# A change to a kernel

A Trainium2 kernel in raw Bass. Each change is traced through the code before it is run; then its result is given, and at the end why.

## The inputs

From the reference program:

~~~python
D_MODEL = 1024
BATCH = 1
SEQ = 256
DEPTH = 2
N_EVEN = (DEPTH + 1) // 2
N_ODD = DEPTH // 2
RMS_EPS = 1e-6
GDN_HEADS = 4
GDN_DK = 128
GDN_DV = 128
GDN_CONV = 4
GDN_CHUNK = 64
GDN_QK = GDN_HEADS * GDN_DK
GDN_VD = GDN_HEADS * GDN_DV
GDN_SPLITS = (GDN_QK, GDN_QK, GDN_VD, GDN_VD, GDN_HEADS, GDN_HEADS)
GDN_COLS = sum(GDN_SPLITS)
RWKV_HEADS = 8
RWKV_HEAD = 64
RWKV_DIM = RWKV_HEADS * RWKV_HEAD
DECAY_LORA = 32
AAA_LORA = 32
MV_LORA = 32
GATE_LORA = 96
RWKV_LN_EPS = 64e-5
RWKV_SPLITS = (RWKV_DIM, RWKV_DIM, RWKV_DIM, DECAY_LORA, AAA_LORA, GATE_LORA)
RWKV_COLS = sum(RWKV_SPLITS)
EV_COLS = GDN_COLS + RWKV_COLS
MIX_WIDTH_EVEN = GDN_VD + RWKV_DIM
DIL_PATTERNS = ((128, 1), (512, 4), (2048, 16))
N_DIL_GROUPS = len(DIL_PATTERNS)
DIL_HEADS = 8
DIL_HEAD_DIM = 64
DIL_WIDTH = DIL_HEADS * DIL_HEAD_DIM
DIL_QKV = N_DIL_GROUPS * DIL_WIDTH
OD_COLS = 3 * DIL_QKV
ATT_BLOCK = 128
ROPE_THETA = 10000.0
N_GROUPS = 4
EXPERTS_PER_GROUP = 4
EXPERT_FF = 256
~~~

The reference program's inputs, by name, type and shape:

~~~text
x: float32 [1, 256, 1024]
positions: int32 [1, 256]
ev_norm: float32 [1, 1024]
ev_w_in: float32 [1, 1024, 3752]
rwkv_vres_down: float32 [0, 1024, 32]
ev_w_out: float32 [1, 1024, 1024]
gdn_conv_w: float32 [1, 4, 1536]
gdn_A_log: float32 [1, 4]
gdn_dt_bias: float32 [1, 4]
gdn_norm: float32 [1, 128]
rwkv_mu: float32 [1, 1696]
rwkv_w0: float32 [1, 512]
rwkv_w2: float32 [1, 32, 512]
rwkv_a0: float32 [1, 512]
rwkv_a2: float32 [1, 32, 512]
rwkv_g2: float32 [1, 96, 512]
rwkv_k_k: float32 [1, 512]
rwkv_k_a: float32 [1, 512]
rwkv_r_k: float32 [1, 8, 64]
rwkv_ln_w: float32 [1, 512]
rwkv_ln_b: float32 [1, 512]
rwkv_vres_mu: float32 [0, 32]
rwkv_v0: float32 [0, 512]
rwkv_v2: float32 [0, 32, 512]
od_norm: float32 [1, 1024]
od_w_in: float32 [1, 1024, 4608]
od_w_out: float32 [1, 512, 1024]
ffn_norm: float32 [2, 1024]
moe_w_group: float32 [2, 1024, 4]
moe_w_expert: float32 [2, 4, 1024, 4]
moe_w1: float32 [2, 16, 1024, 256]
moe_w3: float32 [2, 16, 1024, 256]
moe_w2: float32 [2, 16, 256, 1024]
final_norm: float32 [1024]
~~~

## The kernel

This version passes the check below. Parts that the changes do not touch are left out, as marked.

~~~python
from contextlib import ExitStack
import numpy as np
import concourse.bass as bass
from concourse import mybir
P = 128
F32 = mybir.dt.float32
F32R = mybir.dt.float32r
I32 = mybir.dt.int32
U32 = mybir.dt.uint32
ALU = mybir.AluOpType
ACT = mybir.ActivationFunctionType
AX = mybir.AxisListType
ADD, SUB, MUL, MAX, EQ = ALU.add, ALU.subtract, ALU.mult, ALU.max, ALU.is_equal
SMALL_DMAS = 16
D = 1024
S = 256
NT = S // P
# ... lines 18 to 100 left out
class Stream:
    SLOTS = 3
    def __init__(self, plan):
        self.plan = plan
        self.units = []
        self.low_by = []
        self.sems = {}
    def add(self, loads, release, low_by):
        self.units.append((loads, release))
        self.low_by.append(low_by)
    def slot(self, g):
        return g % self.SLOTS
    def landed(self, g):
        count = sum(16 * len(self.units[k][0]) for k in range(g + 1) if k % self.SLOTS == g % self.SLOTS)
        return self.sems["landed"][g % self.SLOTS], count
    def high(self, g):
        return self.sems["high"], g + 1
    def low(self, g):
        return self.sems["low_" + self.low_by[g]], self.low_by[:g + 1].count(self.low_by[g])
    def released(self, g):
        release = self.units[g][1]
        if release in ("used", "h_made", "y_made"):
            return self.sems[release], sum(1 for u in self.units[:g + 1] if u[1] == release)
        return self.sems["made"], self.plan.made(release)
def trunk(nc, x, positions, ev_norm, ev_w_in, ev_w_out, gdn_conv_w, gdn_A_log, gdn_dt_bias, gdn_norm, rwkv_mu,
          rwkv_w0, rwkv_w2, rwkv_a0, rwkv_a2, rwkv_g2, rwkv_k_k, rwkv_k_a, rwkv_r_k, rwkv_ln_w, rwkv_ln_b,
          od_norm, od_w_in, od_w_out, ffn_norm, moe_w_group, moe_w_expert, moe_w1, moe_w3, moe_w2, final_norm,
          const_mats, attn_masks, out):
# ... lines 129 to 132 left out
    def sem(name):
        return ctx.enter_context(nc.semaphore(name))
    consts = sb("consts", [P, const_mats.shape[1]])
    def const(name):
        a, w = CP[name]
        return consts[:, a:a + w]
    ident = const("ident")
    ones = sb("ones", [P, P])
    X = sb("X", [P, NT, D])
# ... lines 142 to 144 left out
    raw = sb("raw", [P, Stream.SLOTS, 1024])
    wh = sb("wh", [P, Stream.SLOTS, 1024], F32R)
    wl = sb("wl", [P, Stream.SLOTS, 1024], F32R)
# ... lines 148 to 194 left out
    fshift = w_(16384, 1024).rearrange("p (t n) -> p t n", t=RT)
    wsb = w_(16384, 512)
    un = w_(16896, 512)
    state_r = w_(17408, 512).rearrange("p (t n) -> p t n", t=RT)
    vnew = w_(17920, 512)
    r1 = w_(26112, 512)
    state_g = w_(26624, 512).rearrange("p (h n) -> p h n", h=GH)
    tmpd = w_(27136, 512)
    ycat = w_(8192, 2048).rearrange("p (t n) -> p t n", t=NT)
    lnw, lnb = KQ[:, :, 0, 0, :], KQ[:, :, 0, 1, :]
    g2sb = AR[0:LORA_G, :, 0, 0, :]
    vb = w_(23552, 1024).rearrange("p (t n) -> p t n", t=NT)
    qkv = w_(0, 2 * 4608).rearrange("p (t n) -> p t n", t=NT)
    qkT = w_(9216, 6144).rearrange("p (i n) -> p i n", n=S)
    masks = w_(15360, 1152)
    probs = w_(16512, 768 * AB).rearrange("p (b n) -> p b n", b=AB)
    pT, scs = [w_(a, 768 * 2).rearrange("p (b n) -> p b n", b=2) for a in (18816, 24960)]
    q_odd = [hn[:, n // 4, S * (n % 4):S * (n % 4) + S] for n in range(8)] + [w_(26496 + S * n, S) for n in range(4)]
    rtmp = w_(21120, 2048).rearrange("p (b s n) -> p b s n", b=2, s=2)
    trig = w_(23168, 512)
    arow = w_(23680, 1024).rearrange("p (t n) -> p t n", t=NT)
    moes = w_(26112, 512).rearrange("p (t n) -> p t n", t=NT)
    moeg = w_(26624, 512).rearrange("p (t n) -> p t n", t=NT)
    sm = {}
    at = GC0 = 0
    for name, n in (("ssq", 2), ("rstd", 2), ("ab", 16), ("beta", 8), ("gx", 8), ("ga", 8), ("gg", 8), ("gc", 8),
                    ("glast", 8), ("egc", 8), ("kd", 8), ("fs", 4), ("bonus", 16), ("stat", 8), ("var", 24),
                    ("logits", 40), ("gm", 2), ("unused", 1), ("gt", 8), ("gt2", 2), ("goh", 8), ("ge", 8), ("gs", 2), ("pg", 2),
                    ("sel", 8), ("v1", 2), ("v2", 2), ("oh1", 8), ("oh2", 8), ("s2", 8), ("dv", 2), ("i1", 2),
                    ("i2", 2), ("inn", 8), ("gates", 32), ("posf", 2), ("mx", AB), ("nmx", AB), ("den", AB), ("rden", AB), ("eal", 4), ("mark", 2)):
        sm[name] = small[:, at:at + n]
        GC0 = at if name == "gc" else GC0
        at += n
    assert at <= 512
    sm["gc2"] = small[:, GC0:GC0 + 16]
    gates = sm["gates"].rearrange("p (t e) -> p t e", t=NT)
# ... lines 231 to 238 stand in the diff
    first_sums = sem("first_sums")
    d_late, half_done = sem("d_late"), sem("half_done")
    ones_set, pads_set, m4_zero = sem("ones_set"), sem("pads_set"), sem("m4_zero")
    router_split_h, router_split = sem("router_split_h"), sem("router_split")
    rms_ready, hn_ready = sem("rms_ready"), sem("hn_ready")
    mixl_ready, lorain_ready, sgate_ready = sem("mixl_ready"), sem("lorain_ready"), sem("sgate_ready")
    kksq_ready, rkr_ready, cols_ready, decay_in, decay_out = (sem("kksq_ready"), sem("rkr_ready"), sem("cols_ready"),
                                                               sem("decay_in"), sem("decay_out"))
    fv_ready, convv_ready, conv_done, silu_in, silu_exp = (sem("fv_ready"), sem("convv_ready"), sem("conv_done"),
                                                           sem("silu_in"), sem("silu_exp"))
    conv_silu, rden_ready, beta_done = sem("conv_silu"), sem("rden_ready"), sem("beta_done")
    gsq_ready, kq_ready = sem("gsq_ready"), sem("kq_ready")
    gate_in, gate_exp, g_ready, ug_ready, dt_in, dt_exp, gc_exp = (sem("gate_in"), sem("gate_exp"), sem("g_ready"),
                                                                   sem("ug_ready"), sem("dt_in"), sem("dt_exp"),
                                                                   sem("gc_exp"))
    one_head, terms_ready = sem("one_head"), sem("terms_ready")
    inverse_ready, gated_ready = sem("inverse_ready"), sem("gated_ready")
    var_ready, deviation_ready = sem("var_ready"), sem("deviation_ready")
    r1_ready, z_exp, ycat_ready = sem("r1_ready"), sem("z_exp"), sem("ycat_ready")
    x_ready = sem("x_ready")
    route_in, route_exp, gates_ready = sem("route_in"), sem("route_exp"), sem("gates_ready")
    kknorm_done, kqnorm_done, gT_high, gT_low = sem("kknorm_done"), sem("kqnorm_done"), sem("gT_high"), sem("gT_low")
    columns_low = sem("columns_low")
    h_made, silu_done, g_made, gT_made, gT_copied, y_made = (sem("h_made"), sem("silu_done"), sem("g_made"),
                                                             sem("gT_made"), sem("gT_copied"), sem("y_made"))
    q_zeros = sem("q_zeros")
    trig_in, trig_done, rope_ready, roped = sem("trig_in"), sem("trig_done"), sem("rope_ready"), sem("roped")
    scores_ready, probs_ready, out_ready = sem("scores_ready"), sem("probs_ready"), sem("out_ready")
    plan = PsumPlan({"act": act_read, "dve": dve_read})
    def plan_norm(tag):
        for n in range(4):
            plan.add(f"{tag}nt{n}", "dve")
    def plan_router(tag):
        plan.segment(6, norm=4)
        plan.add(f"{tag}rt", "dve")
        plan.add(f"{tag}rl", "dve")
        plan.segment()
    FORM = [("i0", k) for k in range(8, 12)]
    for k in range(9):
# ... lines 278 to 285 stand in the diff
                 ("gk0", "act"), ("gk1", "act"), ("gq0", "act"), ("gq1", "act"), ("vt0", "act"), ("vt1", "act"),
                 ("gv0", "act"), ("gv1", "act"), ("bon", "dve"), ("z0", "act"), ("z1", "act"),
                 ("kt0", "act"), ("bt0", "act"), ("gc", "dve"), ("gb0", "dve"), ("gb1", "dve"),
                 ("gss0", "act"), ("gss1", "act"), ("gss2", "act"), ("gss3", "act"), ("gkt", "dve"), ("ga0", "dve"), ("ga1", "dve"), ("ga2", "dve"),
                 ("ga3", "dve"), ("gvt0", "act"), ("gvt1", "act")):
        plan.add(n, e)
    for kind, q in FORM:
        plan.add(f"{kind}{q}" if kind == "m" else f"i0_{q}", "dve")
    for n, (l, g) in enumerate(INV0):
        if n == 0:
            plan.add(f"i1_{l}_{g}", "dve")
        if n + 1 < len(INV0):
            l1, g1 = INV0[n + 1]
            plan.add(f"i1_{l1}_{g1}", "dve")
        plan.add(f"i2_{l}_{g}", "dve")
        if n and INV0[n - 1][0] < LEVELS - 1:
            plan.add("tr_%d_%d" % INV0[n - 1], "act")
    for n, e in (("w0", "act"), ("gz0", "dve"), ("u0", "act"), ("gs1", "act"), ("st", "dve"), ("y0", "act"),
                 ("gp1", "dve"), ("go0", "act"), ("w1", "act"), ("gz1", "dve"), ("u1", "act"), ("go1", "act"),
                 ("gos", "dve"), ("y1", "act"), ("lg0", "dve"), ("lg1", "dve")):
        plan.add(n, e)
    for n in range(4):
        plan.add(f"yt{n}", "dve")
    for t in range(NT):
        for half in range(2):
            plan.add(f"op{t}{half}", "dve")
    plan_norm("b")
    plan_router("b")
    plan_norm("c")
    for s in range(9):
        for t in range(NT):
            plan.add(f"s{s}{t}", "dve" if s < 6 else "act")
        if 1 <= s <= 6:
            for t in range(NT):
                plan.add(f"qt{s - 1}{t}", "act")
    HT_ = [(h, t) for h in range(AH) for t in range(NT)]
    def plan_scores(h, t):
# ... lines 323 to 340 left out
    plan_norm("d")
    plan_router("d")
    stream = Stream(plan)
    stream.sems = {"landed": landed, "high": high, "low_pool": low_pool, "low_dve": low_dve, "used": used,
# ... lines 345 to 349 left out
    def unit_cols(loads, release, low_by):
        stream.add([(("cols", a, n), src) for a, n, src in loads], release, low_by)
# ... lines 352 to 354 left out
    def add_strip(src, c0, last, low_by, pool_first=0):
        for j in range(4):
            stream.add([(("chunks", 0, 512), src[:, 2 * j:2 * j + 2, c0:c0 + 512])], last if j == 3 else "used",
                       "pool" if j < pool_first else low_by)
    def add_rows(src, n, last, low_by):
        for c in range(n):
            stream.add([(("row", 0, D), src[:, c, :])], last if c == n - 1 else "used", low_by)
# ... lines 362 to 364 left out
    def down_load(layer, e, k):
        return [(("row", 0, D), expert(moe_w2, layer, e).rearrange("(k p) n -> p k n", p=P)[:, k, :])]
    def expert(w, layer, e):
        return w[layer, e] if isinstance(e, int) else w[layer, bass.ds(e, 1)].rearrange("o a b -> (o a) b")
    def add_moe(layer):
        first = len(stream.units)
        for e in range(NE + 1):
            if e < NE:
                for u in range(4):
                    stream.add(hidden_loads(layer, e, u), "h_made" if u == 3 else "used",
                               "pool" if e == 0 and u < Stream.SLOTS else "dve")
            if e:
                for k in range(2):
                    stream.add(down_load(layer, e - 1, k), "y_made" if k else "used", "dve")
        return first
    unit_cols([(0, 64, ev_k[:, :, C_LORA:C_LORA + 64]), (64, 8, ev_k[:, :, C_AB:C_AB + 8]), (72, 56, ev_k[:, :, 0:56])],
              "loraA", "pool")
    unit_cols([(0, 96, ev_k[:, :, C_LORA + 64:C_LORA + 160]), (96, 32, ev_k[:, :, 0:32])], "loraB", "pool")
    U_K = len(stream.units)
    for c0, names in ((C_RK, "k"), (C_R, "r"), (C_RV, "v"), (C_K, "gk"), (C_Q, "gq"), (C_V, "gv")):
        add_tiles(c0, (f"{names}0", f"{names}1"))
    U_Z = len(stream.units)
    add_strip(ev_k, C_Z, "z1", "pool")
    U_EVO = len(stream.units)
    add_rows(evo_k, KC, "op11", "pool")
    MOE = [add_moe(0)]
    U_OD = len(stream.units)
    for n in range(9):
        add_strip(od_k, 512 * n, f"s{n}1", "dve", Stream.SLOTS if n == 0 else 0)
    U_ODO = len(stream.units)
    add_rows(odo_k, 4, "ao11", "dve")
    MOE.append(add_moe(1))
    def view(buf, g, kind):
        flat = buf[:, stream.slot(g), :]
        if kind == "cols":
            return flat.rearrange("p (c n) -> p c n", c=KC)
        return flat.rearrange("p (c n) -> p c n", c=2) if kind == "chunks" else flat
    LANDED_PER_STEP = [16 * (len(stream.units[MOE[0] + 4 + u][0]) + len(stream.units[MOE[0] + 7 + u][0]))
                       for u in range(3)]
    RELEASED_PER_STEP = {"used": 4, "h_made": 1, "y_made": 1}
    def step_unit(layer, e, u):
        return MOE[layer] + 4 + 6 * (e - 1) + u
    block = ctx.enter_context(nc.Block())
    @block.sync
# ... lines 409 to 418 stand in the diff
                (P_A0, rwkv_a0.rearrange("o (t p) -> (o t) p", p=P), 4),
                (P_KK, rwkv_k_k.rearrange("o (t p) -> (o t) p", p=P), 4),
                (P_KA, rwkv_k_a.rearrange("o (t p) -> (o t) p", p=P), 4),
                (P_RK, rwkv_r_k[0].rearrange("(t h) d -> t (h d)", h=2), 4)]
        sp.wait_ge(pads_set, 1)
        for r, src, n in rows:
# ... lines 425 to 440 stand in the diff
                      (gab[:, 0, :], gdn_A_log[0].partition_broadcast(P)),
                      (gab[:, 1, :], gdn_dt_bias[0].partition_broadcast(P)),
                      (possb[:, :], positions[0].rearrange("(t p) -> p t", p=P))]
        for l in range(2):
            small_dmas.append((router[:, l, :, 0:NG], moe_w_group[l].rearrange("(p c) g -> p c g", c=KC)))
            for g in range(NG):
                small_dmas.append((router[:, l, :, NG + 4 * g:NG + 4 * g + 4],
                                   moe_w_expert[l, g].rearrange("(p c) e -> p c e", c=KC)))
        assert len(small_dmas) == SMALL_DMAS
        for dst, src in small_dmas:
            sp.dma_start(dst, src, allow_slow_non_contiguous=True).then_inc(d_small, 16)
        for g in range(Stream.SLOTS, U_EVO + Stream.SLOTS):
            load(g)
        sp.wait_ge(made, plan.made("m15"))
        for dst, src in ((lnw, rwkv_ln_w[0].partition_broadcast(P).rearrange("p (h n) -> p h n", h=4)),
                         (lnb, rwkv_ln_b[0].partition_broadcast(P).rearrange("p (h n) -> p h n", h=4)),
                         (g2sb, rwkv_g2[0].rearrange("p (h n) -> p h n", h=4))):
            sp.dma_start(dst, src).then_inc(d_late, 16)
        for g in range(U_EVO + Stream.SLOTS, MOE[0]):
            load(g)
        def experts(layer):
            for g in range(MOE[layer], step_unit(layer, 2, 0)):
                load(g)
            with sp.Fori(0, NE - 2) as i:
                for u in range(6):
                    loads = hidden_loads(layer, i + 2, u) if u < 4 else down_load(layer, i + 1, u - 4)
                    load(step_unit(layer, 2, u), loads, i)
            for g in range(step_unit(layer, NE, 0), step_unit(layer, NE, 2)):
                load(g)
        experts(0)
        sp.dma_start(masks, attn_masks).then_inc(d_mask, 16)
        for g in range(U_OD, MOE[1]):
            load(g)
        experts(1)
        sp.dma_start(w_(0, D), final_norm.partition_broadcast(P)).then_inc(d_fin, 16)
        outr = out[0].rearrange("(t p) n -> p t n", p=P)
        for t in range(NT):
            sp.wait_ge(out_ready, t + 1)
            sp.dma_start(outr[:, t, :], hn[:, t, :]).then_inc(d_out, 16)
        sp.wait_ge(d_out, 16 * NT)
    @block.gpsimd
    def _(pool):
# ... lines 483 to 489 left out
        def low_part(g):
            pool.wait_ge(*stream.high(g))
            if g >= Stream.SLOTS:
                pool.wait_ge(*stream.released(g - Stream.SLOTS))
            nc.gpsimd.tensor_tensor(wl[:, stream.slot(g), :], raw[:, stream.slot(g), :],
                                    wh[:, stream.slot(g), :].bitcast(F32), SUB).then_inc(low_pool, 1)
        for g in range(U_EVO + Stream.SLOTS):
# ... lines 497 to 510 left out
        pool.wait_ge(d_small, 16 * SMALL_DMAS)
# ... lines 512 to 520 left out
                                         sm["bonus"][:, 8 * t:8 * t + 8].unsqueeze(2).broadcast_to([P, RH, RD]), MUL))
            vh = vb[:, t, :].rearrange("p (h n) -> p h n", h=4)
            nc.gpsimd.tensor_tensor(vh, vh, lnb, ADD).then_inc(terms_ready, 1)
        for t in range(NT):
            pool.wait_ge(inverse_ready, t + 1)
            o = ycat[:, t, 0:512].rearrange("p (h n) -> p h n", h=GH)
            step(nc.gpsimd.tensor_tensor(o, o, sm["var"][:, 12 * t:12 * t + GH].unsqueeze(2).broadcast_to([P, GH, GD]),
                                         MUL))
            nc.gpsimd.tensor_tensor(ycat[:, t, 0:512], ycat[:, t, 0:512], zr[:, t, :], MUL).then_inc(gated_ready, 1)
        for g in range(U_EVO + Stream.SLOTS, MOE[0] + Stream.SLOTS):
            low_part(g)
        for g in range(U_OD, U_OD + Stream.SLOTS):
            low_part(g)
        pool.wait_ge(made, plan.made("cnt3"))
        nc.gpsimd.memset(qkT[:, 0:12, :], 0.0).then_inc(q_zeros, 1)
        nc.gpsimd.memset(w_(26496, 4 * S), 0.0).then_inc(q_zeros, 1)
        nc.gpsimd.memset(hn[:, :, :], 0.0).then_inc(q_zeros, 1)
        for s in range(6):
            for t in range(NT):
                n = NT * s + t
                pool.wait_ge(rope_ready, n + 1)
                nc.gpsimd.tensor_tensor(qkv[:, t, 512 * s:512 * s + 512], rtmp[:, n % 2, 0, 0:512],
                                        rtmp[:, n % 2, 1, 0:512], ADD).then_inc(roped, 1)
        for g in range(MOE[1], MOE[1] + Stream.SLOTS):
            low_part(g)
    @block.scalar
    def _(act):
        steps = [0]
        def step(ins):
            steps[0] += 1
            ins.then_inc(s_act, 1)
            act.wait_ge(s_act, steps[0])
        def take(name):
            act.wait_ge(made, plan.made(name))
            return psum[:, plan.bank(name), :]
        def load_sqrt():
            step(nc.scalar.activation(sm["unused"], eps6[:, 0:1], ACT.Sqrt))
# ... lines 558 to 564 stand in the diff
        split = [0]
        def highs(upto):
            for g in range(split[0], upto):
                high_part(g)
            split[0] = max(split[0], upto)
        def high_part(g, i=None, rounds=(6, 6)):
            s_, v = stream.landed(g)
            act.wait_ge(s_, v if i is None else i * rounds[0] + v)
            if g >= Stream.SLOTS:
                s_, v = stream.released(g - Stream.SLOTS)
                act.wait_ge(s_, v if i is None else i * rounds[1] + v)
            nc.scalar.copy(wh[:, stream.slot(g), :], raw[:, stream.slot(g), :]).then_inc(high, 1)
        def columns_high(tag, k):
            if k == 0:
                act.wait_ge(d_gains, 16 * 4)
            for n in range(4):
                b_ = take(f"{tag}nt{n}")
                for j in range(2):
                    c = 2 * n + j
                    ins = nc.scalar.activation(hTh[:, c, :], b_[:, 256 * j:256 * j + 256], ACT.Copy,
                                               scale=gains[:, k, c:c + 1])
# ... lines 586 to 593 stand in the diff
        b = take("loraA")
        nc.scalar.copy(rawL[0:72, 0, 1:257], b[0:72, 0:256]).then_inc(act_read, 1)
        highs(4)
        b = take("loraB")
        nc.scalar.copy(rawL[0:96, 1, 1:257], b[0:96, 0:256]).then_inc(act_read, 1)
        highs(5)
        b = take("ab")
        nc.scalar.copy(sm["ab"], b[:, 0:16]).then_inc(act_read, 1)
        def raw_tiles(buf, pad, tile, name, last):
            highs(last + 1 + Stream.SLOTS)
            b_ = take(name)
            nc.scalar.copy(buf[:, tile:tile + 2, pad:pad + 256], b_.rearrange("p (t n) -> p t n", t=2)
                           ).then_inc(act_read, 1)
        raw_tiles(rawB, 1, 0, "k0", U_K + 1)
        raw_tiles(rawB, 1, 2, "k1", U_K + 3)
        act.wait_ge(mixl_ready, 2)
        nc.scalar.activation(fe2[0:32, 0, :], fe2[0:32, 0, :], ACT.Tanh).then_inc(lorain_ready, 1)
        nc.scalar.activation(sgate[:, :], fe2[0:96, 1, :], ACT.Sigmoid).then_inc(sgate_ready, 1)
        for k, (name, dst) in enumerate((("wz0", fsg), ("wz1", fsg), ("az0", fal), ("az1", fal))):
            b = take(name)
            for j in range(2):
                t = 2 * (k % 2) + j
                ins = nc.scalar.activation(dst[:, t, :], b[:, 256 * j:256 * j + 256], ACT.Sigmoid,
                                           bias=par[:, P_W0 + 4 * (k // 2) + t:P_W0 + 4 * (k // 2) + t + 1])
            ins.then_inc(act_read, 1)
        act.wait_ge(*plan.emptied("ab"))
        abv = sm["ab"].rearrange("p (c s h) -> p c s h", c=2, s=2)
        nc.scalar.activation(sm["beta"].rearrange("p (c h) -> p c h", c=2), abv[:, :, 1, :],
                             ACT.Sigmoid).then_inc(beta_done, 1)
        raw_tiles(rawB, 1, 4, "r0", U_K + 5)
        raw_tiles(rawB, 1, 6, "r1", U_K + 7)
        highs(U_K + 12)
        for k in range(2):
            b = take(f"ss{k}")
            nc.scalar.activation(ft[:, 2 * k:2 * k + 2, :], b.rearrange("p (t n) -> p t n", t=2), ACT.Ln,
                                 bias=eps6[:, 0:1]).then_inc(act_read, 1)
        raw_tiles(rawB, 1, 8, "v0", U_K + 9)
# ... lines 631 to 644 left out
        highs(U_K + 21)
# ... lines 646 to 660 left out
        highs(U_EVO + Stream.SLOTS)
# ... lines 662 to 677 left out
        def one_head_of(dst, src, h):
            nc.scalar.activation(dst, src, ACT.Copy, scale=const("heads64")[:, RD * h:RD * h + 1]).then_inc(one_head, 1)
# ... lines 680 to 721 left out
        highs(MOE[0])
        def moe(layer):
            act.wait_ge(route_in, 2 * layer + 1)
            nc.scalar.activation(sm["ge"], sm["ge"], ACT.Exp).then_inc(route_exp, 1)
            highs(MOE[layer] + 6)
            act.wait_ge(route_in, 2 * layer + 2)
            nc.scalar.activation(sm["dv"], sm["dv"], ACT.Exp).then_inc(route_exp, 1)
            def hidden_highs(e, us, i=None):
                for u in us:
                    g = step_unit(layer, e, u)
                    high_part(g, i, (2 * LANDED_PER_STEP[u % 3], 2 * RELEASED_PER_STEP[stream.units[g - 3][1]]))
            def silu(e, i=None):
                v = NE * layer + e + 1
                act.wait_ge(h_made, v if i is None else i * 2 + v)
                nc.scalar.activation(moes, psum[:, 4 + 2 * (e % 2):6 + 2 * (e % 2), 0:FF],
                                     ACT.Silu).then_inc(silu_done, 1)
            def transposed_high(e, i=None):
                v = NE * layer + e + 1
                act.wait_ge(gT_made, v if i is None else i * 2 + v)
                if e or layer:
                    act.wait_ge(y_made, v - 1 if i is None else i * 2 + v - 1)
# ... lines 743 to 756 left out
            highs(step_unit(layer, NE, 0) + 2)
        norm_squares(1)
        highs(MOE[0] + Stream.SLOTS)
        columns_high("b", 1)
        moe(0)
        norm_squares(2)
        highs(U_OD + Stream.SLOTS)
        columns_high("c", 2)
# ... lines 765 to 776 left out
        for s in range(9):
            for t in range(NT):
                if t == 0:
                    highs(min(U_OD + 4 * s + 4 + Stream.SLOTS, MOE[1]))
# ... lines 781 to 821 left out
        highs(MOE[1])
        norm_squares(3)
        highs(MOE[1] + Stream.SLOTS)
        columns_high("d", 3)
# ... lines 826 to 828 left out
    def _(pe):
# ... lines 830 to 838 left out
        def norm_columns(tag, k):
            banks = [fill(f"{tag}nt{n}") for n in range(4)]
            for t in range(NT):
                pe.wait_ge(hn_ready, NT * k + t + 1)
                for c in range(KC):
                    at_ = 256 * (c % 2) + P * t
                    ins = nc.tensor.transpose(banks[c // 2][:, at_:at_ + P], hn[:, t, P * c:P * c + P], ident)
                    if t == NT - 1 and c % 2:
                        ins.then_inc(made, 1)
        def unit(g, i=None):
            s_, v = stream.low(g)
            pe.wait_ge(s_, v if i is None else i * 12 + v)
# ... lines 851 to 857 left out
        def column_tile(out_, g, tag=None):
            unit(g)
            h_, l_ = view(wh, g, "cols"), view(wl, g, "cols")
            for c in range(KC):
                columns_there(tag, c)
                ins_ = mm3(out_, h_[:, c, :], l_[:, c, :], hTh[:, c, :], hTl[:, c, :], c == 0, c == KC - 1)
            return ins_
        def col_pair(name, g):
            b_ = fill(name)
            column_tile(b_[:, 0:256], g).then_inc(used, 1)
            column_tile(b_[:, 256:512], g + 1).then_inc(made, 1)
        def row_strip(names, g, tag=None):
            banks = [fill(name) for name in names]
            for j in range(4):
                unit(g + j)
                columns_there(tag, 2 * j)
                h_, l_ = view(wh, g + j, "chunks"), view(wl, g + j, "chunks")
                for t in range(NT):
                    v_ = slice(P * t, P * t + P)
                    for c in range(2):
                        k = 2 * j + c
                        ins_ = mm3(banks[t], hTh[:, k, v_], hTl[:, k, v_], h_[:, c, :], l_[:, c, :], k == 0,
                                   k == KC - 1)
                    if j == 3:
                        ins_.then_inc(made, 1)
                if j < 3:
                    ins_.then_inc(used, 1)
        def row_block(names, g, n, columns):
            banks = [fill(name) for name in names]
            for c in range(n):
                unit(g + c)
                if c % 2 == 0:
                    pe.wait_ge(*plan.emptied(f"{columns}{c // 2}"))
                h_, l_ = view(wh, g + c, "row"), view(wl, g + c, "row")
                for t in range(NT):
                    v_ = slice(P * t, P * t + P)
                    for half in range(2):
                        w = slice(512 * half, 512 * half + 512)
                        ins_ = mm3(banks[2 * t + half], hTh[:, c, v_], hTl[:, c, v_], h_[:, w], l_[:, w], c == 0,
                                   c == n - 1)
                        if c == n - 1:
# ... lines 899 to 909 stand in the diff
        column_tile(b[:, 0:256], 1).then_inc(made, 1)
        pe.wait_ge(*plan.emptied("loraA"))
        b = fill("ab")
        for t in range(NT):
# ... lines 914 to 919 stand in the diff
        for name, lo, hi in (("wz", 0, 32), ("az", 32, 64)):
            for k in range(2):
                b = fill(f"{name}{k}")
                for j in range(2):
                    c0 = P * (2 * k + j)
                    ins = mm(b[:, 256 * j:256 * j + 256], loraw[lo:hi, c0:c0 + P], fe2[lo:hi, 0, :])
                ins.then_inc(made, 1)
        col_pair("r0", U_K + 4)
        col_pair("r1", U_K + 6)
        pe.wait_ge(kksq_ready, 1)
        for k in range(2):
            b = fill(f"ss{k}")
            for j in range(2):
                ins = mm(b[:, 256 * j:256 * j + 256], const("heads64"), ft[:, 2 * k + j, :])
            ins.then_inc(made, 1)
        col_pair("v0", U_K + 8)
        col_pair("v1", U_K + 10)
        col_pair("gk0", U_K + 12)
        col_pair("gk1", U_K + 14)
        col_pair("gq0", U_K + 16)
        col_pair("gq1", U_K + 18)
        def four_transposes(name, of):
            b_ = fill(name)
            for j in range(4):
                ins_ = nc.tensor.transpose(b_[:, P * j:P * j + P], of(j), ident)
            ins_.then_inc(made, 1)
        pe.wait_ge(fv_ready, 1)
        for t in range(NT):
            four_transposes(f"vt{t}", lambda j: fv[:, j, P * t:P * t + P])
        col_pair("gv0", U_K + 20)
        col_pair("gv1", U_K + 22)
        pe.wait_ge(rkr_ready, 1)
        b = fill("bon")
        for t in range(NT):
            for j in range(RT):
                ins = mm(b[:, 8 * t + 2 * j:8 * t + 2 * j + 2], fr[:, j, P * t:P * t + P],
# ... lines 956 to 1002 left out
        for kind, q in FORM:
            if kind == "m":
# ... lines 1005 to 1122 left out
        def moe(tag, layer):
            def hidden(e, us, i=None):
                for u in us:
                    g = step_unit(layer, e, u) if e else MOE[layer] + u
                    unit(g, i)
                    if u == 0 and e >= 2:
                        v = NE * layer + e - 1
                        pe.wait_ge(gT_low, v if i is None else i * 2 + v)
                    h_, l_ = view(wh, g, "chunks"), view(wl, g, "chunks")
# ... lines 1132 to 1138 left out
            def gated_transposes(e, i=None):
                v = NE * layer + e + 1
                pe.wait_ge(g_made, v if i is None else i * 2 + v)
# ... lines 1142 to 1146 left out
            def down(e, i=None):
                v = NE * layer + e + 1
                pe.wait_ge(gT_low, v if i is None else i * 2 + v)
                for k in range(2):
                    g = step_unit(layer, e + 1, 4 + k)
                    unit(g, i)
                    h_, l_ = view(wh, g, "row"), view(wl, g, "row")
                    for t in range(NT):
                        ins_ = down_tile(t, k, h_, l_, i is None and e == 0 and k == 0)
# ... lines 1156 to 1162 left out
            def last_down():
# ... lines 1164 to 1166 left out
                for t in range(NT):
                    for k in range(2):
                        g = step_unit(layer, NE, k)
                        ins_ = down_tile(t, k, view(wh, g, "row"), view(wl, g, "row"), False)
# ... lines 1171 to 1190 left out
        norm_columns("b", 1)
        moe("b", 0)
        norm_columns("c", 2)
# ... lines 1194 to 1250 left out
        norm_columns("d", 3)
        moe("d", 1)
    @block.vector
    def _(dve):
        counts = {}
        def then(ins, s_=None):
# ... lines 1257 to 1264 left out
        def tt(o, a, b_, op, s_=None):
            then(V.tensor_tensor(o, a, b_, op), s_)
        def ts(o, a, s1, s2, op0, op1=None, s_=None):
            if op1 is None:
# ... lines 1269 to 1271 left out
        def stt(o, a, s1, b_, op0, op1, s_=None):
            then(V.scalar_tensor_tensor(out=o, in0=a, scalar=s1, in1=b_, op0=op0, op1=op1), s_)
        def reduce(o, a, op, s_=None):
            then(V.tensor_reduce(o, a, AX.X, op), s_)
        halves = [0]
        def rms_rows(tag, k):
            for t in range(NT):
                dve.wait_ge(rms_ready, NT * k + t + 1)
                then(V.reciprocal(sm["rstd"][:, t:t + 1], sm["rstd"][:, t:t + 1]))
                ts(hn[:, t, :].rearrange("q (c p) -> q p c", c=KC), X[:, t, :].rearrange("q (p c) -> q p c", c=KC),
                   sm["rstd"][:, t:t + 1], None, MUL, s_=hn_ready)
            for n in range(4):
                b_ = take(f"{tag}nt{n}")
                halves[0] += 1
                dve.wait_ge(half_done, halves[0])
                for j in range(2):
                    c = 2 * n + j
                    ins = V.scalar_tensor_tensor(out=hTl[:, c, :], in0=b_[:, 256 * j:256 * j + 256],
                                                 scalar=gains[:, k, c:c + 1], in1=hTh[:, c, :].bitcast(F32),
                                                 op0=MUL, op1=SUB)
                then(ins, dve_read)
        def columns_low_of(names):
            for n, name in enumerate(names):
                b_ = take(name)
                halves[0] += 1
                dve.wait_ge(half_done, halves[0])
                v_ = hTh[:, 2 * n:2 * n + 2, :].bitcast(F32)
                then(V.tensor_tensor(hTl[:, 2 * n:2 * n + 2, :], b_.rearrange("p (c n) -> p c n", c=2), v_, SUB),
                     dve_read)
        split = [MOE[0]]
        def low_part(g, i=None):
            s_, v = stream.high(g)
            dve.wait_ge(s_, v if i is None else i * 12 + v)
            V.tensor_tensor(wl[:, stream.slot(g), :], raw[:, stream.slot(g), :],
                            wh[:, stream.slot(g), :].bitcast(F32), SUB).then_inc(low_dve, 1)
        def lows(upto):
            for g in range(split[0], upto):
# ... lines 1309 to 1318 stand in the diff
            stt(fe2[0:w, j, :], ft[0:w, j, :], par[0:w, P_MUL + j:P_MUL + j + 1], rawL[0:w, j, 1:257], MUL, ADD,
                s_=mixl_ready)
        def shift(n, name, dst, mu):
            dve.wait_ge(*plan.emptied(name))
            r_ = rawB[:, 4 * n:4 * n + 4, :]
            tt(ft if n == 0 else fshift, r_[:, :, 0:256], r_[:, :, 1:257], SUB)
            for j in range(4):
                stt(dst[:, j, :], (ft if n == 0 else fshift)[:, j, :], par[:, P_MU + mu + j:P_MU + mu + j + 1],
                    r_[:, j, 1:257], MUL, ADD, s_=fv_ready if name == "v1" and j == 3 else None)
        shift(0, "k1", fk, 4)
        for j in range(RT):
            ts(fkk[:, j, :], fk[:, j, :], par[:, P_KK + j:P_KK + j + 1], None, MUL)
        tt(ft, fkk, fkk, MUL, s_=kksq_ready)
        dve.wait_ge(*plan.emptied("az1"))
        for j in range(RT):
            for c in range(2):
                v = slice(CH * c, CH * c + CH)
                then(V.tensor_tensor_scan(fdx[:, j, v], ones[:, :], fsg[:, j, v], 0.0, MUL, ADD))
        mid = fdx.rearrange("p t (c n) -> p t c n", c=2)
        fsv = sm["fs"].rearrange("p (t o) -> p t o", o=1)
        tt(fsv, mid[:, :, 0, CH - 1:CH], mid[:, :, 0, CH // 2:CH // 2 + 1], SUB)
        tt(fsv, fsv, mid[:, :, 1, CH // 2:CH // 2 + 1], ADD)
        tt(fd.rearrange("p t (c n) -> p t c n", c=2), mid,
           mid[:, :, :, CH // 2:CH // 2 + 1].broadcast_to([P, RT, 2, CH]), SUB)
        tt(fdx, fd, fsg, SUB, s_=decay_in)
        then(V.memset(sm["mark"], 0.0), decay_in)
        shift(1, "r1", fr, 0)
        shift(2, "v1", fv, 8)
        dve.wait_ge(kknorm_done, 1)
        tt(fkk, fkk, ft, MUL)
        tt(ft, fkk, fal, MUL)
        for j in range(RT):
            ts(fal[:, j, :], fal[:, j, :], par[:, P_KA + j:P_KA + j + 1], omka[:, j:j + 1], MUL, ADD)
        tt(fk, fk, fal, MUL)
        dve.wait_ge(decay_out, 3)
        tt(Bt, ft, fd, MUL)
        tt(Kt, fk, fd, MUL)
# ... lines 1356 to 1392 left out
        tt(gtmp, kqf, kqf, MUL, s_=gsq_ready)
# ... lines 1394 to 1423 left out
        causal2 = consts[:, a0:a0 + 2 * P].bitcast(U32).unsqueeze(1).broadcast_to([P, 2, 2 * P])
        a0 = CP["level0"][0]
        assert CP["level0t"][0] == a0 + P
        pairs2 = consts[:, a0:a0 + 2 * P].bitcast(U32).unsqueeze(1).broadcast_to([P, 2, 2 * P])
        for kind, q in FORM:
            if kind == "m":
# ... lines 1430 to 1506 left out
        def add_residual(prefix):
            for t in range(NT):
                for half in range(2):
                    b_ = take(f"{prefix}{t}{half}")
                    o = X[:, t, 512 * half:512 * half + 512]
                    tt(o, o, b_, ADD, s_=dve_read)
                then(V.memset(sm["mark"], 0.0), x_ready)
# ... lines 1514 to 1517 left out
        def top(dst, src, best):
            tt(pairs(dst), pairs(src), best.unsqueeze(2).broadcast_to([P, NT, 4]), EQ)
            tt(pairs(dst), pairs(dst), const("rank4").unsqueeze(1).broadcast_to([P, NT, 4]), MUL)
            reduce(sm["gt2"], pairs(dst), MAX)
            tt(pairs(dst), pairs(dst), sm["gt2"].unsqueeze(2).broadcast_to([P, NT, 4]), EQ)
# ... lines 1523 to 1559 left out
        def moe(tag, layer):
            route(tag, layer)
            def gate(e, i=None):
                v = NE * layer + e + 1
                dve.wait_ge(silu_done, v if i is None else i * 2 + v)
                for t in range(NT):
                    ge = gates[:, t, e:e + 1] if i is None else gates[:, t, bass.ds(i * 2 + e, 1)]
# ... lines 1567 to 1569 left out
            def transposed_low(e, i=None):
                v = NE * layer + e + 1
                dve.wait_ge(gT_high, v if i is None else i * 2 + v)
# ... lines 1573 to 1591 left out
            for t in range(NT):
                dve.wait_ge(*((y_made, NE * (layer + 1)) if t else (first_sums, layer + 1)))
                for half in range(2):
                    o = X[:, t, 512 * half:512 * half + 512]
                    tt(o, o, psum[:, 2 * t + half, :], ADD, s_=x_ready if half else None)
        rms_rows("b", 1)
        moe("b", 0)
        rms_rows("c", 2)
# ... lines 1600 to 1624 left out
        for s in range(6):
            for t in range(NT):
                n = NT * s + t
                lows(U_OD + 4 * s + 4 + Stream.SLOTS)
# ... lines 1629 to 1641 left out
        lows(U_ODO + Stream.SLOTS)
        dve.wait_ge(d_mask, 16)
# ... lines 1644 to 1671 left out
        rms_rows("d", 3)
        moe("d", 1)
        dve.wait_ge(d_fin, 16)
        for t in range(NT):
            dve.wait_ge(rms_ready, NT * 4 + t + 1)
            then(V.reciprocal(sm["rstd"][:, t:t + 1], sm["rstd"][:, t:t + 1]))
            stt(hn[:, t, :], X[:, t, :], sm["rstd"][:, t:t + 1], w_(0, D), MUL, MUL, s_=out_ready)
# ... lines 1679 to 1682 left out
def kernel(**inputs):
# ... lines 1684 to 1690 left out
    given["const_mats"], _, given["attn_masks"] = constants()
    for name, a in given.items():
        arrays[f"in_{name}_dram"] = a
        args.append(nc.dram_tensor(f"in_{name}_dram", a.shape, _mybir.dt.from_np(a.dtype), kind="ExternalInput").ap())
    args.append(nc.dram_tensor("out_0_dram", (1, S, D), _mybir.dt.float32, kind="ExternalOutput").ap())
# ... lines 1696 to 1698 left out
~~~

## The check

Each version is built for the chip and then run in the instruction-level simulator with its race detector on. The run must end, and the outputs must be finite and agree with the reference within bounds. A version can fail by a data race, a semaphore race, a deadlock, NaN or inf, wrong values, a read of memory that it has not written, or a refusal by the build. The simulator fills memory that was never written with NaN and refuses most reads of bytes that still belong to an earlier tile.

## Change 1, to the kernel above

~~~diff
--- before.py
+++ after.py
@@ -231,8 +231,9 @@
     eps6 = sb("eps6", [P, 1])
     made, act_read, dve_read = sem("made"), sem("act_read"), sem("dve_read")
     s_act, s_dve, s_pool = sem("act_steps"), sem("dve_steps"), sem("pool_steps")
-    d_const, d_x, d_par, d_small, d_mask = sem("d_const"), sem("d_x"), sem("d_par"), sem("d_small"), sem("d_mask")
-    d_gains = sem("d_gains")
+    d_x = [sem(f"d_x{t}") for t in range(NT)]
+    d_const, d_par, d_small, d_mask = sem("d_const"), sem("d_par"), sem("d_small"), sem("d_mask")
+    d_gains, d_ident = sem("d_gains"), sem("d_ident")
     d_fin, d_out = sem("d_fin"), sem("d_out")
     landed = [sem(f"landed{b}") for b in range(Stream.SLOTS)]
     high, low_pool, low_dve, used = sem("high"), sem("low_pool"), sem("low_dve"), sem("used")
@@ -278,8 +279,8 @@
         FORM += [("m", q) for q in (2 * k, 2 * k + 1) if k < 8]
         FORM += [("i0", k - 1)] if k else []
     INV0 = [(l, g) for l in range(1, LEVELS) for g in range(6)]
+    plan_norm("a")
     plan.add("params", "dve")
-    plan_norm("a")
     for n, e in (("loraA", "act"), ("loraB", "act"), ("ab", "act"), ("k0", "act"), ("k1", "act"),
                  ("wz0", "act"), ("wz1", "act"), ("az0", "act"), ("az1", "act"),
                  ("r0", "act"), ("r1", "act"), ("ss0", "act"), ("ss1", "act"), ("v0", "act"), ("v1", "act"),
@@ -409,10 +410,21 @@
     def _(sp):
         xr = x[0].rearrange("(t p) n -> p t n", p=P)
         for t in range(NT):
-            sp.dma_start(X[:, t, :], xr[:, t, :]).then_inc(d_x, 16)
+            sp.dma_start(X[:, t, :], xr[:, t, :]).then_inc(d_x[t], 16)
         for n, src in enumerate((ev_norm[0], ffn_norm[0], od_norm[0], ffn_norm[1])):
             sp.dma_start(gains[:, n, :], src.rearrange("(p c) -> p c", c=KC)).then_inc(d_gains, 16)
-        sp.dma_start(consts[:, :], const_mats).then_inc(d_const, 16)
+        sp.dma_start(consts[:, 0:P], const_mats[:, 0:P]).then_inc(d_ident, 16)
+        def load(g, loads=None, i=None, per_round=None):
+            loads = loads or stream.units[g][0]
+            if g >= Stream.SLOTS:
+                s_, v = stream.low(g - Stream.SLOTS)
+                sp.wait_ge(s_, v if i is None else i * 6 + v)
+            for (kind, a, n), src in loads:
+                dst = view(raw, g, kind)
+                dst = dst[:, a:a + n] if kind == "row" else dst[:, :, a:a + n]
+                sp.dma_start(dst, src).then_inc(landed[stream.slot(g)], 16)
+        load(0)
+        sp.dma_start(consts[:, P:], const_mats[:, P:]).then_inc(d_const, 16)
         rows = [(P_CONV, gdn_conv_w[0].rearrange("k (t p) -> (k t) p", p=P), 48),
                 (P_MU, rwkv_mu[:, 0:1536].rearrange("o (t p) -> (o t) p", p=P), 12),
                 (P_W0, rwkv_w0.rearrange("o (t p) -> (o t) p", p=P), 4),
@@ -425,16 +437,7 @@
             sp.dma_start(prow[r:r + n, :], src).then_inc(d_par, 16)
         sp.dma_start(prow[P_MUL:P_MUL + 1, 0:64], rwkv_mu[:, 1536:1600]).then_inc(d_par, 16)
         sp.dma_start(prow[P_MUL + 1:P_MUL + 2, 0:96], rwkv_mu[:, 1600:1696]).then_inc(d_par, 16)
-        def load(g, loads=None, i=None, per_round=None):
-            loads = loads or stream.units[g][0]
-            if g >= Stream.SLOTS:
-                s_, v = stream.low(g - Stream.SLOTS)
-                sp.wait_ge(s_, v if i is None else i * 6 + v)
-            for (kind, a, n), src in loads:
-                dst = view(raw, g, kind)
-                dst = dst[:, a:a + n] if kind == "row" else dst[:, :, a:a + n]
-                sp.dma_start(dst, src).then_inc(landed[stream.slot(g)], 16)
-        for g in range(Stream.SLOTS):
+        for g in range(1, Stream.SLOTS):
             load(g)
         small_dmas = [(loraw[0:32, :], rwkv_w2[0]), (loraw[32:64, :], rwkv_a2[0]),
                       (gnw[:, :], gdn_norm[0].partition_broadcast(P)),
@@ -558,7 +561,7 @@
         def norm_squares(k):
             load_sqrt()
             for t in range(NT):
-                act.wait_ge(*((d_x, 16 * NT) if k == 0 else (x_ready, NT * (k - 1) + t + 1)))
+                act.wait_ge(*((d_x[t], 16) if k == 0 else (x_ready, NT * (k - 1) + t + 1)))
                 ssq, rstd = sm["ssq"][:, t:t + 1], sm["rstd"][:, t:t + 1]
                 step(nc.scalar.activation(hn[:, t, :], X[:, t, :], ACT.Square, accum_out=ssq))
                 nc.scalar.activation(rstd, ssq, ACT.Sqrt, scale=1.0 / D, bias=eps6[:, 0:1]).then_inc(rms_ready, 1)
@@ -586,8 +589,9 @@
                 ins.then_inc(half_done, 1)
         act.wait_ge(ones_set, 1)
         norm_squares(0)
+        highs(1)
+        columns_high("a", 0)
         highs(Stream.SLOTS)
-        columns_high("a", 0)
         act.wait_ge(pads_set, 3)
         act.wait_ge(d_small, 16 * SMALL_DMAS)
         nc.scalar.copy(routerh[:, :], router_flat[:, :]).then_inc(router_split_h, 1)
@@ -899,11 +903,11 @@
                             ins_.then_inc(made, 1)
                 if c < n - 1:
                     ins_.then_inc(used, 1)
-        pe.wait_ge(d_const, 16)
+        pe.wait_ge(d_ident, 16)
+        norm_columns("a", 0)
         pe.wait_ge(d_par, 16 * 9)
         b = fill("params")
         nc.tensor.transpose(b[:, 0:P], prow[:, :], ident).then_inc(made, 1)
-        norm_columns("a", 0)
         b = fill("loraA")
         column_tile(b[:, 0:256], 0, "a").then_inc(made, 1)
         b = fill("loraB")
@@ -914,6 +918,7 @@
             ins = nc.tensor.transpose(b[:, 8 * t:8 * t + 8], rawL[64:72, 0, 1 + P * t:1 + P * t + P],
                                       ident[64:72, 64:72])
         ins.then_inc(made, 1)
+        pe.wait_ge(d_const, 16)
         col_pair("k0", U_K)
         col_pair("k1", U_K + 2)
         pe.wait_ge(lorain_ready, 1)
@@ -1309,10 +1314,10 @@
                 if stream.low_by[g] == "dve":
                     low_part(g)
             split[0] = max(split[0], upto)
+        rms_rows("a", 0)
         b = take("params")
         then(V.tensor_copy(par[:, :], b[:, 0:P_ROWS]), dve_read)
         ts(omka[:, :], par[:, P_KA:P_KA + RT], -1.0, 1.0, MUL, ADD)
-        rms_rows("a", 0)
         dve.wait_ge(*plan.emptied("loraB"))
         for j, w in ((0, 64), (1, 96)):
             tt(ft[0:w, j, :], rawL[0:w, j, 0:256], rawL[0:w, j, 1:257], SUB)
~~~

### Trace

1. The hunks, in order.
- Semaphores: `d_x` becomes a list of NT=2 semaphores, and `d_ident` is added.
- Plan: `plan_norm("a")` moves ahead of `plan.add("params", "dve")`. This touches the first PSUM banks and the counts of `made` and `dve_read`.
- SP: X tile t increments `d_x[t]`. The `consts` load is split at column P=128 into `d_ident` and `d_const`. `load` is defined earlier and `load(0)` goes ahead of the second half.
- SP: the old `load` definition goes, and the loop becomes `range(1, Stream.SLOTS)`.
- ACT `norm_squares`: the first wait is per tile.
- ACT start: `highs(1)`, `columns_high("a", 0)`, `highs(3)`.
- PE start: `d_ident`, `norm_columns("a", 0)`, then `d_par` and the params transpose.
- PE: the `d_const` wait goes before `col_pair("k0", U_K)`.
- DVE: `rms_rows("a", 0)` moves ahead of the params copy.

2. Semaphores. Two names are added net. The Trainium skill's overview gives 256 semaphores per core; set against the 256 on the core, of which some are reserved, the printed ones number on the order of a hundred. `d_x[0]`, `d_x[1]` and `d_ident` each receive one DMA's 16 and are awaited at 16. The DMA page says only the full 16 means all data has landed, and warns about two DMAs sharing a semaphore; here none share. The split makes each wait mean one tile. No other printed line names `d_x`.

3. Can tile 0 be read before it lands? ACT t=0 waits `(d_x[0], 16)` and reads `X[:, 0, :]`, the destination of that DMA. At t=1 it waits `d_x[1]`. DVE reads `X[:, t, :]` after `rms_ready` reaches t+1. ACT's Sqrt for tile t raises it, after the Square whose completion `step` awaits. So DVE at t=0 is ordered behind `d_x[0]` and at t=1 behind `d_x[1]`. DVE writes `hn[:, 0, :]` while ACT may write `hn[:, 1, :]`, which are disjoint ranges. `rstd` and `ssq` are also separate columns. This closes.

4. PSUM plan against issue order. The plan now runs ant0, ant1, ant2, ant3, params, loraA, loraB, ab. PE `norm_columns("a", 0)` increments `made` at t=1 for c=1, 3, 5, 7, which gives counts 1 to 4. The params transpose gives 5 and loraA 6. Under the old plan params was 1 and ant0..3 were 2..5, so from loraA on nothing shifts. The TensorE page states that matmuls complete in program order, so the counts identify the instructions.

DVE: `rms_rows` raises `dve_read` for ant0..3 (1 to 4), then the params copy raises it to 5, again in plan order. Had the DVE hunk been missing, a wait on `dve_read` would have named the wrong read; it is present. The body of `PsumPlan` is left out, so exact bank numbers cannot be formed. The five entries are all ended by "dve" and are permuted identically on plan, PE and DVE.

5. Bank reuse. If banks rotate over eight, ant0..3 take 0..3, params 4, loraA 5, loraB 6, ab 7, and k0 reuses bank 0. Its `fill` then waits for ant0's DVE read instead of params'. ACT also reads ant0, in `columns_high`. Is that read ordered before PE's refill? DVE waits `half_done`, raised by ACT's last activation on that bank, before its own read. So `dve_read` of ant0 covers both readers, and ACT and DVE do not read one bank together. PE writing ant1 while ACT reads ant0 would be another bank. az0 reuses bank 4 behind the params copy, which depends on nothing later than `made` 5. This closes.

6. The split of `consts`. `sp.dma_start(consts[:, 0:P], const_mats[:, 0:P])` writes 128 columns on 128 partitions, and the second writes the rest; the regions are disjoint. PE then uses `ident` after `d_ident` only. Is `ident` columns 0..127? `ident = const("ident")` takes its offset from CP, whose definition is left out. Nothing printed contradicts offset 0, and nothing printed proves it; this stays a residual risk.

PE reads between `d_ident` and `d_const`: the hn transposes (ident), the prow transpose (ident), loraA and loraB (`wh`, `wl`, `hTh`, `hTl`), and the ab transposes with `ident[64:72, 64:72]`, a sub-block. The first other constant on PE is `const("heads64")` for ss0, after k0 and hence after the wait.

7. Other engines once took `d_const` indirectly through `made` of params. Which of them reads a constant before a `made` raised after the new wait? DVE up to `shift(0, "k1")` reads `par`, `X`, `gains`, `rawL`, `hTh`, `ft`, `rstd` and PSUM banks, none of them in `consts`. `shift` waits `plan.emptied("k1")`, behind ACT's read of a k1 filled after `d_const`. The printed mask and rank reads come later. ACT's first printed constant is in `one_head_of`, far after k0. Pool's printed early work is `low_part` on `raw` and `wh`. Lines 497 to 510 are left out and cannot be checked.

8. `load(0)` early. Unit 0 has three loads into `raw` slot 0, each +16 on `landed[0]`, so the count is 48 as `stream.landed(0)` expects. `g >= Stream.SLOTS` is false, so there is no wait. `raw` is its own `sb` tensor, not a `w_` view, and the `pads_set` wait that used to stand in front precedes the writes into `prow`. Units 1 and 2 follow later, each once. The later `range(Stream.SLOTS, ...)` loop is unchanged and `load` is defined before every call. The DMA operands are SBUF and DRAM on the SP queue, all legal.

9. Is there a cycle at the start? SP issues X, gains, ident, unit 0 and consts before its first wait, `pads_set`. ACT: squares need `d_x`; `highs(1)` needs `landed[0]`=48; `columns_high` needs `d_gains`=64 and `made` 1..4. PE needs `d_ident` and `hn_ready` 1 and 2. DVE raises `hn_ready` from `rms_ready` alone, now with no params wait ahead of it. Had DVE kept `take("params")` first, PE would have waited on `hn_ready` while DVE waited on `made`=5; the moved `rms_rows` removes that.

Then `highs(3)` takes g=1 and 2 with `split[0]`=1, raising `high` to 2 and 3. Pool's `low_part(0)` needs `high`≥1, so loraA can run; loraB needs `high`≥2, which comes after `columns_high`, which needs only PE work already issued. The first trip of the later loop, `load(3)`, waits `low_pool`≥1 and progresses. ACT's waits on `pads_set` 3 and `d_small` follow as before.

10. Readers of `par`. The DVE copy now comes after `rms_rows`, which scales by `gains`, not `par`. `omka` and the `mixl` lines still follow the copy. ACT's bias reads for wz0 come after `mixl_ready` 2, raised behind the copy. DVE reads `gains` after `half_done`, behind ACT's `d_gains` wait. `d_par` is awaited at 16·9: seven rows plus two `P_MUL` rows are nine DMAs. This closes.

11. Weighing. The riskiest new access is the use of `ident` and the other constants under two semaphores. It is closed for PE by `pe.wait_ge(d_const, 16)` before k0, and leaves CP's unseen offset and the left-out Pool lines. The bank and count order agrees on plan, PE, ACT and DVE, and no cycle was found. The forecast is a pass.

Verdict before the run: it passes the check (chance of passing: 88 in 100).

### Result

The version passed the check.

## Why change 1 passed

A near version failed with a semaphore race:

~~~text
SemaphoreRace: PE (I-1721) waits for semaphore $106 d_const >= 16, which can be met by SP (I-58) (incremented it to 16) and also by SP (I-62) (incremented it to 32): on hardware the wait may pass after either.
~~~

From that version to this one:

~~~diff
--- before.py
+++ after.py
@@ -232,6 +232,7 @@
     made, act_read, dve_read = sem("made"), sem("act_read"), sem("dve_read")
     s_act, s_dve, s_pool = sem("act_steps"), sem("dve_steps"), sem("pool_steps")
-    d_const, d_x, d_par, d_small, d_mask = sem("d_const"), sem("d_x"), sem("d_par"), sem("d_small"), sem("d_mask")
-    d_gains = sem("d_gains")
+    d_x = [sem(f"d_x{t}") for t in range(NT)]
+    d_const, d_par, d_small, d_mask = sem("d_const"), sem("d_par"), sem("d_small"), sem("d_mask")
+    d_gains, d_ident = sem("d_gains"), sem("d_ident")
     d_fin, d_out = sem("d_fin"), sem("d_out")
     landed = [sem(f"landed{b}") for b in range(Stream.SLOTS)]
@@ -410,8 +411,8 @@
         xr = x[0].rearrange("(t p) n -> p t n", p=P)
         for t in range(NT):
-            sp.dma_start(X[:, t, :], xr[:, t, :]).then_inc(d_x, 16)
+            sp.dma_start(X[:, t, :], xr[:, t, :]).then_inc(d_x[t], 16)
         for n, src in enumerate((ev_norm[0], ffn_norm[0], od_norm[0], ffn_norm[1])):
             sp.dma_start(gains[:, n, :], src.rearrange("(p c) -> p c", c=KC)).then_inc(d_gains, 16)
-        sp.dma_start(consts[:, 0:P], const_mats[:, 0:P]).then_inc(d_const, 16)
+        sp.dma_start(consts[:, 0:P], const_mats[:, 0:P]).then_inc(d_ident, 16)
         def load(g, loads=None, i=None, per_round=None):
             loads = loads or stream.units[g][0]
@@ -561,5 +562,5 @@
             load_sqrt()
             for t in range(NT):
-                act.wait_ge(*((d_x, 16 * NT) if k == 0 else (x_ready, NT * (k - 1) + t + 1)))
+                act.wait_ge(*((d_x[t], 16) if k == 0 else (x_ready, NT * (k - 1) + t + 1)))
                 ssq, rstd = sm["ssq"][:, t:t + 1], sm["rstd"][:, t:t + 1]
                 step(nc.scalar.activation(hn[:, t, :], X[:, t, :], ACT.Square, accum_out=ssq))
@@ -903,5 +904,5 @@
                 if c < n - 1:
                     ins_.then_inc(used, 1)
-        pe.wait_ge(d_const, 16)
+        pe.wait_ge(d_ident, 16)
         norm_columns("a", 0)
         pe.wait_ge(d_par, 16 * 9)
@@ -918,5 +919,5 @@
                                       ident[64:72, 64:72])
         ins.then_inc(made, 1)
-        pe.wait_ge(d_const, 32)
+        pe.wait_ge(d_const, 16)
         col_pair("k0", U_K)
         col_pair("k1", U_K + 2)
~~~

The place most easily broken is the split load of `consts`. It turns one DMA into two, and PE now needs the first 128 columns early and the rest later. In the near version both halves incremented `d_const`: SP (I-58) took it to 16 and SP (I-62) to 32. The message says that PE's wait for `d_const >= 16` can be met by either. The rule is on the DMA page: a DMA's engines finish independently, and when two DMAs in flight share a semaphore, increments of the later one can fill the count. PE could then transpose with an `ident` that had not fully landed.

This version sends the first half with `.then_inc(d_ident, 16)`, and `pe.wait_ge(d_ident, 16)` stands before `norm_columns("a", 0)`. The second half alone raises `d_const`, and `pe.wait_ge(d_const, 16)` stands before `col_pair("k0", U_K)`. Each wait has one DMA that can meet it.

The X tiles follow the same rule: `d_x[t]` is awaited at 16 per tile. The near version kept one `d_x` awaited at `16 * NT`, the full total, which was sound but held tile 0 back until both had landed.

The order `ant0` to `ant3`, then `params`, agrees on the plan, PE and DVE.

On a chip. No chip run of this version is shown, and a pass in the simulator leaves that open.

The trace in hindsight. The forecast was right. Steps 2 and 6 decided it: one DMA per semaphore, and PE's use of `ident` alone before `d_const`. Recounted: `made` 1 to 4 for the four norm banks, 5 for params, 6 for loraA; `landed[0]` 48 from three loads; `d_par` nine DMAs.

Step 5 rested on assumed bank numbers, since `PsumPlan` is left out; step 6 on the unseen offset of `ident`; step 7 on left-out Pool lines. The pass does not show the bank numbers, but for the check it settles what rested on these: no bank reuse raced, the first 128 columns serve PE's early transposes, and no unseen early reader of the other constants raced.

To carry over. When one DMA is split so that a consumer can start on the first part, check that each part has its own semaphore, or that every wait asks for the full total, or that the increments a wait does not count are ordered after that wait or after the increments it counts, and that each reader waits for the part it reads.
